# A change to a kernel

A Trainium2 kernel in Tile. Each change is traced through the code before it is run; then its result is given, and at the end why.

## The inputs

From the reference program:

~~~python
D_MODEL = 1024
BATCH = 1
SEQ = 256
DEPTH = 2
N_MIXERS = 2
POOL_WINDOWS = (2, 4, 8, 16)
N_POOL_GROUPS = len(POOL_WINDOWS)
POOL_GROUP_DIM = D_MODEL // N_POOL_GROUPS
HEAD_DIM = 64
N_HEADS = D_MODEL // HEAD_DIM
DIL_CONFIGS = ((128, 1), (512, 4), (2048, 16))
N_DIL_GROUPS = len(DIL_CONFIGS)
ATTN_WIDTH = N_HEADS * HEAD_DIM
QKV_WIDTH = N_DIL_GROUPS * 3 * ATTN_WIDTH
D_FF = 2816
MACARON_WEIGHT = 0.5
ALPHA = (2.0 * DEPTH) ** 0.25
BETA = (8.0 * DEPTH) ** -0.25
LN_EPS = 1e-5
MASK_VALUE = -1e30
kernel_name = "hybrid_pool_dilated_attn_macaron_deepnorm"
_drawn_inputs = setup_inputs
def setup_inputs(seed: int = 0) -> dict:
    key = jax.random.key(seed)
    ks = jax.random.split(key, 16)
    n_pool = (DEPTH + 1) // 2
    n_attn = DEPTH // 2
    f32 = jnp.float32
    def nrm(k, shape, scale):
        return jax.random.normal(k, shape, f32) * scale
    return {
        "x": jax.random.normal(ks[0], (BATCH, SEQ, D_MODEL), f32),
        "ffn1_w_gate": nrm(ks[1], (DEPTH, D_MODEL, D_FF), D_MODEL ** -0.5),
        "ffn1_w_up": nrm(ks[2], (DEPTH, D_MODEL, D_FF), D_MODEL ** -0.5),
        "ffn1_w_down": nrm(ks[3], (DEPTH, D_FF, D_MODEL), BETA * D_FF ** -0.5),
        "ffn2_w_gate": nrm(ks[4], (DEPTH, D_MODEL, D_FF), D_MODEL ** -0.5),
        "ffn2_w_up": nrm(ks[5], (DEPTH, D_MODEL, D_FF), D_MODEL ** -0.5),
        "ffn2_w_down": nrm(ks[6], (DEPTH, D_FF, D_MODEL), BETA * D_FF ** -0.5),
        "ln_gain": 1.0 + nrm(ks[7], (DEPTH, 3, D_MODEL), 0.02),
        "ln_bias": nrm(ks[8], (DEPTH, 3, D_MODEL), 0.02),
        "pool_w_in": nrm(ks[9], (n_pool, D_MODEL, D_MODEL), D_MODEL ** -0.5),
        "pool_w_group": nrm(ks[10], (n_pool, N_POOL_GROUPS, POOL_GROUP_DIM, POOL_GROUP_DIM),
                            POOL_GROUP_DIM ** -0.5),
        "pool_scale": 1.0 + nrm(ks[11], (n_pool, D_MODEL), 0.1),
        "pool_w_out": nrm(ks[12], (n_pool, D_MODEL, D_MODEL), BETA * D_MODEL ** -0.5),
        "attn_w_qkv": nrm(ks[13], (n_attn, D_MODEL, QKV_WIDTH), D_MODEL ** -0.5),
        "attn_w_out": nrm(ks[14], (n_attn, ATTN_WIDTH, D_MODEL), BETA * ATTN_WIDTH ** -0.5),
    }
def setup_inputs(seed=0):
    import zlib
    import numpy as np
    out = dict(_drawn_inputs(seed))
    spreads = {}
    factors = {}
    for name, (base, spread) in spreads.items():
        noise = np.random.default_rng([zlib.crc32(name.encode()), seed]).standard_normal(out[name].shape)
        drawn = base * np.exp(spread * noise) if base else spread * noise
        out[name] = jnp.asarray(drawn.astype(out[name].dtype))
    for name, factor in factors.items():
        out[name] = (out[name] * factor).astype(out[name].dtype)
    return out
~~~

## The kernel

This version passes the check below.

~~~python
import math
from contextlib import ExitStack, contextmanager
import numpy as np
import concourse.bass as bass
import concourse.tile as tile
from concourse import mybir
from concourse._compat import with_exitstack
F32 = mybir.dt.float32
F32R = mybir.dt.float32r
AF = mybir.ActivationFunctionType
ALU = mybir.AluOpType
AX = mybir.AxisListType
PSUM = bass.MemoryType.PSUM
P = 128
D = 1024
S = 256
DEPTH = 2
KT = D // P
D_FF = 2816
NFF = D_FF // P
N_HEADS = 16
HEAD_DIM = 64
N_GROUPS = 3
N_PAIRS = N_HEADS // 2
POOL_WINDOWS = (2, 4, 8, 16)
ALPHA = (2.0 * DEPTH) ** 0.25
LN_EPS = 1e-5
QSCALE = HEAD_DIM ** -0.5
FAR = 1e31
N_TOKEN_MAJOR = 3
N_HELD = 6
N_RAW = 3
AT_PROJ = (KT, KT + 1)
N_EARLY = 0
def _alibi(h):
    return 2.0 ** (-8.0 * (h + 1) / (N_GROUPS * N_HEADS))
@with_exitstack
def tile_trunk(ctx: ExitStack, tc: tile.TileContext, x, x_t, ffn_gu, ffn_d, ln_p, pool_in, pool_group,
               pool_scale, pool_out, attn_qk, attn_v, attn_out, ident_c, dist_c, qscale_c,
               window_c, out):
    nc = tc.nc
    const = ctx.enter_context(tc.tile_pool(name="const", bufs=1))
    wpool = ctx.enter_context(tc.tile_pool(name="wpool", bufs=4))
    xpool = ctx.enter_context(tc.tile_pool(name="xpool", bufs=1))
    lnpool = ctx.enter_context(tc.tile_pool(name="lnpool", bufs=2))
    small = ctx.enter_context(tc.tile_pool(name="small", bufs=4))
    psum = ctx.enter_context(tc.tile_pool(name="psum", bufs=2, space=PSUM))
    def bank(tag):
        return psum.tile([P, 512], F32, tag=tag, name=tag, bufs=4 if tag == "acc" else 2)
    def banks():
        return [bank("acc") for _ in range(2)]
    ident = const.tile([P, P], F32, name="ident")
    neg_half = const.tile([P, 1], F32, name="neg_half")
    nc.vector.memset(neg_half, -0.5)
    def split(hi, lo, src, scale=None):
        if scale is None:
            return (nc.scalar.copy(out=hi, in_=src),
                    nc.vector.tensor_tensor(out=lo, in0=src, in1=hi.bitcast(F32), op=ALU.subtract))
        return (nc.scalar.activation(out=hi, in_=src, func=AF.Copy, scale=scale),
                nc.vector.scalar_tensor_tensor(out=lo, in0=src, scalar=scale, in1=hi.bitcast(F32),
                                               op0=ALU.mult, op1=ALU.subtract))
    @contextmanager
    def behind(instructions):
        with ExitStack() as bctx:
            for ins in instructions or ():
                bctx.enter_context(tc.issue_after(ins.ins))
            yield
    def load_unit(src, pool=None, tag="w", n=2048, cuts=1):
        pool = pool or wpool
        both = pool.tile([P, 2, 2048], F32R, tag=tag, name=tag)
        hi, lo = both[:, 0], both[:, 1]
        half = n // 2
        for i in range(2):
            raw = wpool.tile([P, 1024], F32, tag="raw", name="raw", bufs=N_RAW)
            for j in range(cuts):
                r = slice(j * half // cuts, (j + 1) * half // cuts)
                s = slice(i * half + r.start, i * half + r.stop)
                nc.sync.dma_start(out=raw[:, r], in_=src[:, s])
                split(hi[:, s], lo[:, s], raw[:, r])
        return hi, lo
    def mm3(o, lhs, rhs, first, last):
        (lh, ll), (rh, rl) = lhs, rhs
        nc.tensor.matmul(o, lhsT=lh, rhs=rh, start=first, stop=False)
        nc.tensor.matmul(o, lhsT=lh, rhs=rl, start=False, stop=False)
        nc.tensor.matmul(o, lhsT=ll, rhs=rh, start=False, stop=last)
    def ln_params(i):
        gb = lnpool.tile([P, 2, D], F32, tag="gb", name="gb", bufs=1)
        nc.sync.dma_start(out=gb, in_=ln_p[i:i + 1].broadcast_to([P, 2, D]))
        return gb
    def new_xT():
        return (xpool.tile([P, KT, S], F32R, tag="xTh", name="xTh"),
                xpool.tile([P, KT, S], F32R, tag="xTl", name="xTl"))
    def transpose_x(y, xT, tt, b):
        ts = slice(tt * P, (tt + 1) * P)
        bs = slice(b * 4, (b + 1) * 4)
        tr = bank("tr").rearrange("p (k t) -> p k t", k=4)
        for k in range(4):
            c = b * 4 + k
            nc.tensor.transpose(tr[:, k, :], y[:, c * P:(c + 1) * P], ident)
        return split(xT[0][:, bs, ts], xT[1][:, bs, ts], tr)
    def layer_norm(acc, weight, before, gb):
        y = lnpool.tile([P, D], F32, tag="y", name="y", bufs=4)
        least = min(a.shape[1] for a in acc)
        stats = small.tile([P, 4, 6], F32, tag="stats", name="stats", bufs=2)
        pieces = []
        at = 0
        for a in acc:
            s = slice(at, at + a.shape[1])
            pieces.append(s)
            nc.vector.scalar_tensor_tensor(out=y[:, s], in0=before[:, s], scalar=ALPHA / weight, in1=a,
                                           op0=ALU.mult, op1=ALU.add)
            for c in range(s.start, s.stop, least):
                nc.vector.bn_stats(out=stats[:, c // least, :], in_=y[:, c:c + least])
            at = s.stop
        mv = small.tile([P, 2], F32, tag="mv", name="mv")
        nc.vector.bn_aggr(out=mv, in_=stats[:, :D // least])
        ve = small.tile([P, 1], F32, tag="ve", name="ve")
        nc.vector.tensor_scalar_add(ve, mv[:, 1:2], LN_EPS / weight ** 2)
        rstd = small.tile([P, 1], F32, tag="rstd", name="rstd")
        nc.gpsimd.tensor_tensor(out=rstd, in0=ve, in1=neg_half, op=ALU.pow)
        for s in pieces:
            nc.vector.scalar_tensor_tensor(out=y[:, s], in0=y[:, s], scalar=mv[:, 0:1], in1=gb[:, 0, s],
                                           op0=ALU.subtract, op1=ALU.mult)
        for s in pieces:
            nc.vector.scalar_tensor_tensor(out=y[:, s], in0=y[:, s], scalar=rstd, in1=gb[:, 1, s],
                                           op0=ALU.mult, op1=ALU.add)
        return y, pieces
    def finish(steps, weight, before, gb, at, prefetch, early):
        xT = new_xT()
        ahead = [load() for load in prefetch[:early]]
        run = steps(0)
        acc = next(run)
        for _ in run:
            pass
        ys = [layer_norm(acc, weight, before[0], gb)[0]]
        ahead += [load() for load in prefetch[early:]]
        run = steps(1)
        acc = next(run)
        for n, _ in enumerate(run):
            for b in range(2):
                if n == at[b]:
                    transpose_x(ys[0], xT, 0, b)
        ys.append(layer_norm(acc, weight, before[1], gb)[0])
        return xT, ys, [lambda b=b: transpose_x(ys[1], xT, 1, b) for b in range(2)], ahead
    def finish_last(steps, weight, before, gb):
        for tt in range(2):
            run = steps(tt)
            acc = next(run)
            for _ in run:
                pass
            y, pieces = layer_norm(acc, weight, before[tt], gb)
            for s in pieces:
                nc.sync.dma_start(out=out[tt * P:(tt + 1) * P, s], in_=y[:, s])
    def ffn_pools():
        fctx = ExitStack()
        return fctx, [fctx.enter_context(tc.tile_pool(name=n, bufs=b, reuse_waits="tile"))
                      for n, b in (("hpool", 2), ("dpool", 3))]
    def ffn_first(i, *pool):
        return [lambda f=f: load_unit(ffn_gu[i, f], *pool) for f in range(N_TOKEN_MAJOR)]
    def ffn(i, n_ln, xT, ys, second, pools, units=None, prefetch=None):
        first, last = units is None, prefetch is None
        fctx, (hpool, dpool) = pools
        with fctx:
            last_place = fctx.enter_context(tc.tile_pool(name="dlast", bufs=1, side="right", reuse_waits="tile"))
            xh, xl = xT
            hT = {}
            dw = {}
            ends = None
            n_major = 0 if first else N_TOKEN_MAJOR
            def gate(ps_g, ps_u, out):
                nc.scalar.activation(out=out, in_=ps_g, func=AF.Silu)
                nc.vector.tensor_tensor(out=out, in0=out, in1=ps_u, op=ALU.mult)
            def down_unit(f):
                if f % 2 == 1:
                    with behind(ends):
                        dw[f // 2] = load_unit(ffn_d[i, f // 2], last_place if f // 2 % 4 == 0 else dpool, "d")
            if n_major:
                hmh = hpool.tile([P, n_major, S], F32R, name="hmh", bufs=1)
                hml = hpool.tile([P, n_major, S], F32R, name="hml", bufs=1)
                for f in range(n_major):
                    hT[f] = (hmh[:, f], hml[:, f])
                hm = [hpool.tile([P, n_major * P], F32, tag="hm", name="hm") for _ in range(2)]
                def major(tt, f):
                    ts = slice(tt * P, (tt + 1) * P)
                    wh, wl = units[f]
                    ps = bank("mm")
                    for k in range(KT):
                        ks = slice(k * 256, (k + 1) * 256)
                        mm3(ps[:, :256], (xh[:, k, ts], xl[:, k, ts]), (wh[:, ks], wl[:, ks]),
                            k == 0, k == KT - 1)
                    gate(ps[:, :P], ps[:, P:2 * P], hm[tt][:, f * P:(f + 1) * P])
                def major_T(tt):
                    tr = bank("tr")[:, :n_major * P]
                    for f in range(n_major):
                        fs = slice(f * P, (f + 1) * P)
                        nc.tensor.transpose(tr[:, fs], hm[tt][:, fs], ident)
                    ts = slice(tt * P, (tt + 1) * P)
                    split(hmh[:, :, ts], hml[:, :, ts], tr.rearrange("p (f t) -> p f t", f=n_major))
                for f in range(n_major):
                    major(0, f)
                    if f == n_major - 2:
                        second[0]()
                        ends = second[1]()
                for f in range(n_major):
                    major(1, f)
                    if f == 0:
                        major_T(0)
            acc = [banks() for _ in range(2)]
            if last:
                acc[1] = [acc[1][0], acc[1][1][:, :256], bank("tr")[:, :256]]
            def down(f, tt, j):
                hh, hl = hT[f]
                wh, wl = dw[f // 2]
                ts = slice(tt * P, (tt + 1) * P)
                n = acc[tt][j].shape[1]
                at = (f % 2) * D + sum(a.shape[1] for a in acc[tt][:j])
                mm3(acc[tt][j], (hh[:, ts], hl[:, ts]), (wh[:, at:at + n], wl[:, at:at + n]), f == 0, f == NFF - 1)
            done = 0
            for f in range(NFF):
                if f >= n_major:
                    if first and f == 0:
                        wh, wl = load_first(xT)
                    else:
                        with behind(ends):
                            wh, wl = load_unit(ffn_gu[i, f], cuts=2 if first and f == 1 else 1)
                    whv = wh.rearrange("p (k m n) -> p k m n", k=KT, m=2)
                    wlv = wl.rearrange("p (k m n) -> p k m n", k=KT, m=2)
                    if first and f == 0:
                        parts = [bank("mm")[:, :S] for _ in range(2)]
                        order = [(m, k) for k in range(KT) for m in range(2)]
                    else:
                        ps = bank("mm")
                        parts = [ps[:, :S], ps[:, S:]]
                        order = [(m, k) for m in range(2) for k in range(KT)]
                    for m, k in order:
                        mm3(parts[m], (whv[:, k, m], wlv[:, k, m]), (xh[:, k], xl[:, k]), k == 0, k == KT - 1)
                        if n_major and f == n_major and (m, k) == (1, KT // 2 - 1):
                            major_T(1)
                    hT[f] = (hpool.tile([P, S], F32R, tag="hTh", name="hTh", bufs=N_HELD + 1),
                             hpool.tile([P, S], F32R, tag="hTl", name="hTl", bufs=N_HELD + 1))
                    h = hpool.tile([P, S], F32, tag="h", name="h")
                    gate(*parts, h)
                    split(hT[f][0], hT[f][1], h)
                down_unit(f)
                if f == 6:
                    gb = ln_params(n_ln)
                    if first:
                        load_x(ys)
                while n_major <= f and done < min(f, NFF - N_HELD):
                    for tt in range(2):
                        for j in range(len(acc[tt])):
                            down(done, tt, j)
                    done += 1
            def steps(tt):
                yield acc[tt]
                for j in range(len(acc[tt])):
                    for f in range(NFF - N_HELD, NFF):
                        down(f, tt, j)
                        yield
            if last:
                return finish_last(steps, 0.5, ys, gb)
            return finish(steps, 0.5, ys, gb, (N_HELD, N_HELD + 1), prefetch, len(prefetch))
    def project_out(units, lhs, i, ys, early, prefetch):
        w = [load_unit(units[u]) for u in range(4)]
        gb = ln_params(i)
        def steps(tt):
            ts = slice(tt * P, (tt + 1) * P)
            acc = banks()
            yield acc
            for ks in ([range(early), range(early, KT)] if tt == 0 else [range(KT)]):
                for j in range(2):
                    for k in ks:
                        wh, wl = w[k // 2]
                        lh, ll = lhs[k]
                        s = slice((k % 2) * D + j * 512, (k % 2) * D + (j + 1) * 512)
                        mm3(acc[j], (lh[:, ts], ll[:, ts]), (wh[:, s], wl[:, s]), k == 0, k == KT - 1)
                        yield
        return finish(steps, 1.0, ys, gb, AT_PROJ, prefetch, N_EARLY)
    def pool_mixer(xT, second, w):
        yctx = ExitStack()
        yp = yctx.enter_context(tc.tile_pool(name="yp", bufs=1, side="right", reuse_waits="tile"))
        yT = [(yp.tile([P, S], F32R, name=f"yTh{e}"), yp.tile([P, S], F32R, name=f"yTl{e}")) for e in range(KT)]
        with ExitStack() as pctx:
            pp = pctx.enter_context(tc.tile_pool(name="pp", bufs=1, reuse_waits="tile"))
            xh, xl = xT
            uh = pp.tile([P, 2, D], F32R, name="uh")
            ul = pp.tile([P, 2, D], F32R, name="ul")
            for tt in range(2):
                ts = slice(tt * P, (tt + 1) * P)
                acc = banks()
                for j in range(2):
                    for k in range(KT):
                        wh, wl = w[k // 2]
                        s = slice((k % 2) * D + j * 512, (k % 2) * D + (j + 1) * 512)
                        mm3(acc[j], (xh[:, k, ts], xl[:, k, ts]), (wh[:, s], wl[:, s]), k == 0, k == KT - 1)
                        if tt == 0 and j == 1 and k in (1, 2):
                            second[k - 1]()
                    s = slice(j * 512, (j + 1) * 512)
                    split(uh[:, tt, s], ul[:, tt, s], acc[j])
            scale = pp.tile([P, KT], F32, name="scale")
            nc.sync.dma_start(out=scale, in_=pool_scale)
            win = load_unit(window_c)
            gw = [t.rearrange("p (g c e) -> p g c e", g=4, c=2) for t in load_unit(pool_group)]
            def pooled(g):
                ps = bank("mm")
                for c in range(2):
                    cs = slice((2 * g + c) * P, (2 * g + c + 1) * P)
                    for tt in range(2):
                        ws = slice((4 * tt + g) * S, (4 * tt + g + 1) * S)
                        mm3(ps[:, c * S:(c + 1) * S], (uh[:, tt, cs], ul[:, tt, cs]),
                            (win[0][:, ws], win[1][:, ws]), tt == 0, tt == 1)
                mh = pp.tile([P, 2 * S], F32R, tag="mh", name="mh", bufs=2)
                ml = pp.tile([P, 2 * S], F32R, tag="ml", name="ml", bufs=2)
                split(mh, ml, ps)
                return mh, ml
            def grouped(g, m):
                ps = bank("tr")
                for e in range(2):
                    es = slice(e * P, (e + 1) * P)
                    for c in range(2):
                        cs = slice(c * S, (c + 1) * S)
                        mm3(ps[:, e * S:(e + 1) * S], (gw[0][:, g, c, es], gw[1][:, g, c, es]),
                            (m[0][:, cs], m[1][:, cs]), c == 0, c == 1)
                ks = [2 * g + e for e in range(2)]
                for e, k in enumerate(ks):
                    nc.scalar.activation(out=yT[k][0], in_=ps[:, e * S:(e + 1) * S], func=AF.Copy,
                                         scale=scale[:, k:k + 1])
                for e, k in enumerate(ks):
                    nc.vector.scalar_tensor_tensor(out=yT[k][1], in0=ps[:, e * S:(e + 1) * S],
                                                   scalar=scale[:, k:k + 1], in1=yT[k][0].bitcast(F32),
                                                   op0=ALU.mult, op1=ALU.subtract)
            before = None
            for g in range(4):
                now = pooled(g)
                if before is not None:
                    grouped(g - 1, before)
                before = now
            grouped(3, before)
        return yctx, yT
    def attn_v_units(p):
        return [load_unit(attn_v[p, n], n=1536) for n in range(2)]
    def attention(xT, second, ahead):
        octx = ExitStack()
        op = octx.enter_context(tc.tile_pool(name="op", bufs=1, side="right", reuse_waits="tile"))
        oT = [(op.tile([P, S], F32R, name=f"oTh{p}"), op.tile([P, S], F32R, name=f"oTl{p}")) for p in range(N_PAIRS)]
        with ExitStack() as actx:
            ap = actx.enter_context(tc.tile_pool(name="ap", bufs=2, reuse_waits="tile"))
            xh, xl = xT
            dist = ap.tile([P, 2, 512], F32, name="dist", bufs=1)
            nc.sync.dma_start(out=dist, in_=dist_c)
            qscale = ap.tile([P, N_PAIRS], F32, name="qscale", bufs=1)
            nc.sync.dma_start(out=qscale, in_=qscale_c)
            NKB = 4
            kbs = []
            for n in range(NKB):
                kb = (ap.tile([P, 2, S], F32R, name=f"kbh{n}", bufs=1),
                      ap.tile([P, 2, S], F32R, name=f"kbl{n}", bufs=1))
                for t in kb:
                    nc.gpsimd.memset(t[0:64, 1, :].bitcast(F32), 0.0)
                    nc.gpsimd.memset(t[64:128, 0, :].bitcast(F32), 0.0)
                kbs.append(kb)
            v12s = []
            for n in range(2):
                t = ap.tile([P, 2, 2, 2, P], F32, name=f"v12_{n}", bufs=1)
                nc.gpsimd.memset(t[:, :, :, :, 64:128], 0.0)
                v12s.append(t)
            v0s = {}
            def values(p, wv, tt):
                v12 = v12s[p % 2]
                ts = slice(tt * P, (tt + 1) * P)
                ps = bank("mm")
                for k in range(KT):
                    wh, wl = wv[k // 4]
                    ks = slice((k % 4) * 384, (k % 4 + 1) * 384)
                    mm3(ps[:, :384], (xh[:, k, ts], xl[:, k, ts]), (wh[:, ks], wl[:, ks]), k == 0, k == KT - 1)
                v = ap.tile([P, 2, 2, 64], F32R, tag="v0", name="v0", bufs=4)
                split(v[:, :, 0, :], v[:, :, 1, :], ps[:, :P].rearrange("p (h e) -> p h e", h=2))
                v0s[p, tt] = v
                for g in range(2):
                    nc.scalar.copy(out=v12[:, tt, g, :, 0:64],
                                   in_=ps[:, P + g * P:P + (g + 1) * P].rearrange("p (h e) -> p h e", h=2))
            values(0, ahead[0], 0)
            values(1, ahead[1], 0)
            second[0]()
            second[1]()
            values(0, ahead[0], 1)
            values(1, ahead[1], 1)
            for p in range(N_PAIRS):
                if p > 1:
                    wv = attn_v_units(p)
                    for tt in range(2):
                        values(p, wv, tt)
                v0 = [v0s[p, tt] for tt in range(2)]
                v12 = v12s[p % 2]
                qs, ks_ = [], []
                for g in range(N_GROUPS):
                    wh, wl = load_unit(attn_qk[p, g])
                    whv = wh.rearrange("p (k m n) -> p k m n", k=KT, m=2)
                    wlv = wl.rearrange("p (k m n) -> p k m n", k=KT, m=2)
                    ps = [bank("mm"), bank("acc")]
                    for m in range(2):
                        for k in range(KT):
                            mm3(ps[m][:, :S], (whv[:, k, m], wlv[:, k, m]),
                                (xh[:, k], xl[:, k]), k == 0, k == KT - 1)
                        if m == 0:
                            q = (ap.tile([P, S], F32R, tag="qh", name="qh", bufs=4),
                                 ap.tile([P, S], F32R, tag="ql", name="ql", bufs=4))
                            split(q[0], q[1], ps[0][:, :S], scale=qscale[:, p:p + 1])
                    kb = kbs[(p * N_GROUPS + g) % NKB]
                    rows = [slice(h * 64, (h + 1) * 64) for h in range(2)]
                    for h, r in enumerate(rows):
                        nc.scalar.copy(out=kb[0][r, h, :], in_=ps[1][r, :S])
                    for h, r in enumerate(rows):
                        nc.vector.tensor_tensor(out=kb[1][r, h, :], in0=ps[1][r, :S],
                                                in1=kb[0][r, h, :].bitcast(F32), op=ALU.subtract)
                    qs.append(q)
                    ks_.append(kb)
                ph = [(ap.tile([P, 2, S], F32R, tag="ph", name="ph", bufs=3),
                       ap.tile([P, 2, S], F32R, tag="pl", name="pl", bufs=3),
                       ap.tile([P, 2, 2, P], F32, tag="p12", name="p12", bufs=3)) for _ in range(2)]
                for tt in range(2):
                    ts = slice(tt * P, (tt + 1) * P)
                    sc = banks()
                    sb = sc[1].rearrange("p (h g k) -> p h g k", h=2, g=2)
                    mm3(sc[0], (qs[0][0][:, ts], qs[0][1][:, ts]),
                        tuple(t.rearrange("p h k -> p (h k)") for t in ks_[0]), True, True)
                    for g in (1, 2):
                        mm3(sb[:, :, g - 1, :], (qs[g][0][:, ts], qs[g][1][:, ts]),
                            tuple(t[:, :, ts] for t in ks_[g]), True, True)
                    for h in range(2):
                        s = ap.tile([P, 512], F32, tag="s", name="s", bufs=4)
                        nm = FAR * 1e3
                        for b in range(2):
                            least = small.tile([P, 1], F32, tag="nm", name="nm", bufs=8)
                            bs = slice(b * 256, (b + 1) * 256)
                            nc.vector.tensor_tensor_reduce(
                                out=s[:, bs], in0=dist[:, tt, bs], in1=sc[b][:, h * 256:(h + 1) * 256],
                                scale=_alibi(2 * p + h), scalar=nm, op0=ALU.add, op1=ALU.min, accum_out=least)
                            nm = least
                        total = small.tile([P, 1], F32, tag="total", name="total")
                        nc.scalar.activation(out=s, in_=s, func=AF.Exp, bias=nm, scale=-1.0, accum_out=total)
                        inv = small.tile([P, 1], F32, tag="inv", name="inv")
                        nc.vector.reciprocal(out=inv, in_=total)
                        nc.vector.tensor_scalar_mul(s, s, inv)
                        tr = bank("tr").rearrange("p (n q) -> p n q", n=4)
                        for n in range(4):
                            nc.tensor.transpose(tr[:, n, :], s[:, n * P:(n + 1) * P], ident)
                        split(ph[h][0][:, :, ts], ph[h][1][:, :, ts], tr[:, 0:2, :])
                        nc.scalar.copy(out=ph[h][2][:, tt], in_=tr[:, 2:4, :])
                of = ap.tile([P, S], F32, tag="of", name="of")
                o = bank("tr").rearrange("p (h q) -> p h q", h=2)
                for h in range(2):
                    n = 0
                    for kt in range(2):
                        for part in range(2):
                            nc.tensor.matmul(o[:, h, :], lhsT=v0[kt][:, h].rearrange("p a e -> p (a e)"),
                                             rhs=ph[h][part][:, kt, :], start=n == 0, stop=False)
                            n += 1
                    for tt in range(2):
                        for g in range(2):
                            nc.tensor.matmul(o[:, h, tt * P:(tt + 1) * P], lhsT=v12[:, tt, g, h, :],
                                             rhs=ph[h][2][:, tt, g, :], start=False, stop=(tt, g) == (1, 1))
                rest = ap.tile([64, 2, S], F32, tag="rest", name="rest")
                nc.scalar.copy(out=rest, in_=o[64:128])
                for h in range(2):
                    nc.vector.tensor_tensor(out=of[h * 64:(h + 1) * 64, :], in0=o[0:64, h, :], in1=rest[:, h, :], op=ALU.add)
                split(oT[p][0], oT[p][1], of)
        return octx, oT
    def load_first(xT):
        both = wpool.tile([P, 2, 2048], F32R, tag="w", name="w")
        hi, lo = both[:, 0], both[:, 1]
        raw_x = [lnpool.tile([P, D], F32, tag="y", name="y", bufs=4) for _ in range(2)]
        raw_w = [wpool.tile([P, 1024], F32, tag="raw", name="raw", bufs=N_RAW) for _ in range(2)]
        at = 0
        for ks in (1, 1, 2, 2, 2):
            n = ks * 256
            r = slice(at % 1024, at % 1024 + n)
            s = slice(at, at + n)
            k = at // 256
            rx, rw = raw_x[at // 1024][:, r], raw_w[at // 1024][:, r]
            nc.sync.dma_start(out=rx, in_=x_t[:, s])
            nc.sync.dma_start(out=rw, in_=ffn_gu[0, 0][:, s])
            split(xT[0][:, k:k + ks], xT[1][:, k:k + ks], rx.rearrange("p (k t) -> p k t", k=ks))
            split(hi[:, s], lo[:, s], rw)
            at += n
        return hi, lo
    def load_x(ys):
        for tt in range(2):
            nc.sync.dma_start(out=ys[tt], in_=x[tt * P:(tt + 1) * P, :])
        nc.sync.dma_start(out=ident, in_=ident_c)
    nc.scalar.activation(out=neg_half, in_=neg_half, func=AF.Silu)
    nc.vector.memset(neg_half, -0.5)
    xT = new_xT()
    ys = [lnpool.tile([P, D], F32, tag="y", name="y", bufs=4) for _ in range(2)]
    xT, ys, second, ahead = ffn(0, 0, xT, ys, None, ffn_pools(),
                                prefetch=[lambda u=u: load_unit(pool_in[u]) for u in range(4)])
    held, lhs = pool_mixer(xT, second, ahead)
    pools = ffn_pools()
    xT, ys, second, ahead = project_out(pool_out, lhs, 1, ys, 6, ffn_first(1, pools[1][1], "d"))
    held.close()
    xT, ys, second, ahead = ffn(1, 2, xT, ys, second, pools, ahead, ffn_first(2))
    xT, ys, second, ahead = ffn(2, 3, xT, ys, second, ffn_pools(), ahead,
                                [lambda p=p: attn_v_units(p) for p in range(2)])
    held, lhs = attention(xT, second, ahead)
    pools = ffn_pools()
    xT, ys, second, ahead = project_out(attn_out, lhs, 4, ys, 7, ffn_first(3, pools[1][1], "d"))
    held.close()
    ffn(3, 5, xT, ys, second, pools, ahead)
def _order():
    return np.arange(S).reshape(16, 4, 4).transpose(2, 1, 0).reshape(-1)
def _constants():
    t = _order()
    ident = np.eye(P, dtype=np.float32)
    gap = np.abs(t[:, None] - t[None, :]).astype(np.float64)
    near = np.where(gap <= 64, gap, FAR)
    qscale = np.empty((P, N_PAIRS), np.float32)
    for h in range(N_HEADS):
        qscale[(h % 2) * 64:(h % 2 + 1) * 64, h // 2] = -QSCALE / _alibi(h)
    dist = np.empty((P, 2, 512), np.float32)
    for tt in range(2):
        r = slice(tt * P, (tt + 1) * P)
        dist[:, tt, :256] = near[r]
        for g, d in ((1, 4), (2, 16)):
            same = (t[r, None] - t[None, r]) % d == 0
            step = 2.0 ** (-8.0 * g / N_GROUPS)
            dist[:, tt, 128 + g * 128:256 + g * 128] = np.where(same, gap[r, r] * step, FAR)
    window = np.zeros((4, S, S), np.float32)
    for g, w in enumerate(POOL_WINDOWS):
        lo, hi = np.clip(t - w // 2, 0, S), np.clip(t + w // 2, 0, S)
        inside = (t[:, None] >= lo[None, :]) & (t[:, None] < hi[None, :])
        window[g] = inside / (hi - lo).astype(np.float64) - np.eye(S)
    window = window.reshape(4, 2, P, S).transpose(2, 1, 0, 3).reshape(P, 2048)
    return ident, dist, qscale, np.ascontiguousarray(window)
def _rows_in_pairs(w):
    lead, (k, n) = w.shape[:-2], w.shape[-2:]
    w = w.reshape(*lead, k // 256, 2, P, n)
    return np.ascontiguousarray(np.swapaxes(w, -3, -2)).reshape(*lead, k // 256, P, 2 * n)
def _layout(a):
    order = _order()
    x = np.ascontiguousarray(np.asarray(a["x"]).reshape(S, D)[order])
    gu, dn = [], []
    for i in range(DEPTH):
        for n in ("ffn1", "ffn2"):
            two = np.stack([a[f"{n}_w_gate"][i], a[f"{n}_w_up"][i]])
            two = two.reshape(2, KT, P, NFF, P).transpose(3, 2, 1, 0, 4)
            gu.append(two.reshape(NFF, P, KT * 2 * P))
            dn.append(_rows_in_pairs(a[f"{n}_w_down"][i]))
    ln = np.stack([a["ln_gain"].reshape(DEPTH * 3, D), a["ln_bias"].reshape(DEPTH * 3, D)], axis=1)
    group = a["pool_w_group"][0].reshape(4, 2, P, 256).transpose(2, 0, 1, 3).reshape(P, 2048)
    scale = a["pool_scale"][0].reshape(KT, P).T
    qkv = a["attn_w_qkv"][0].reshape(KT, P, N_GROUPS, 3, N_PAIRS, P)
    qk = qkv[:, :, :, :2].transpose(4, 2, 1, 0, 3, 5).reshape(N_PAIRS, N_GROUPS, P, KT * 2 * P)
    v = qkv[:, :, :, 2].reshape(2, 4, P, N_GROUPS, N_PAIRS, P).transpose(4, 0, 2, 1, 3, 5)
    v = v.reshape(N_PAIRS, 2, P, 4 * N_GROUPS * P)
    x_t = x.T.reshape(KT, P, S).transpose(1, 0, 2).reshape(P, KT * S)
    arrays = [x, x_t, np.stack(gu), np.stack(dn), ln, _rows_in_pairs(a["pool_w_in"][0]), group, scale,
              _rows_in_pairs(a["pool_w_out"][0]), qk, v, _rows_in_pairs(a["attn_w_out"][0]), *_constants()]
    return [np.ascontiguousarray(t) for t in arrays]
_NAMES = ["x", "x_t", "ffn_gu", "ffn_d", "ln_p", "pool_in", "pool_group", "pool_scale", "pool_out",
          "attn_qk", "attn_v", "attn_out", "ident", "dist", "qscale", "window"]
def kernel(**inputs):
    import concourse.bacc as _bacc
    from concourse.bass_utils import run_bass_kernel_spmd as _run
    nc = _bacc.Bacc("TRN2", target_bir_lowering=False, num_devices=1)
    arrays, args = {}, []
    for name, a in zip(_NAMES, _layout({k: np.asarray(v) for k, v in inputs.items()})):
        arrays[f"in_{name}_dram"] = a
        args.append(nc.dram_tensor(f"in_{name}_dram", a.shape, mybir.dt.from_np(a.dtype), kind="ExternalInput").ap())
    args.append(nc.dram_tensor("out_dram", (S, D), F32, kind="ExternalOutput").ap())
    with tile.TileContext(nc) as tc:
        tile_trunk(tc, *args)
    got = _run(nc, [arrays], core_ids=[0]).results[0]["out_dram"]
    result = np.empty((1, S, D), got.dtype)
    result[0, _order()] = got
    return result
~~~

## The check

Each version is built for the chip and then run in the instruction-level simulator with its race detector on. The run must end, and the outputs must be finite and agree with the reference within bounds. A version can fail by a data race, a semaphore race, a deadlock, NaN or inf, wrong values, a read of memory that it has not written, or a refusal by the build. The simulator fills memory that was never written with NaN and refuses most reads of bytes that still belong to an earlier tile. Tile gives a tile its slot at its first write; tiles of one tag take their slots in the order in which the code first writes them, while other ready work may be reordered; a deadlock over slots is found when the kernel is built. The race detector takes semaphore waits and drains, with what follows from them, as order. Queue order serves between TensorE's matmuls and transposes, except in the row-tile case below; on another engine it does not order a compute instruction's write after an earlier compute instruction's read, whatever the distance. It also counts as data races, when nothing orders them, two engines on one PSUM bank and 32-partition quadrant, reads included; two matmuls from different row tiles of one tiling mode into one bank and quadrant; and two Pool instructions in which different Q7 cores both read or both write the same 16 partitions, the cores being counted from each operand's start partition. A wait on an engine's compute instruction covers its earlier compute instructions. Most reads of SBUF or PSUM bytes last written under another tensor's name are refused, padding included.

## Change 1, to the kernel above

~~~diff
--- before.py
+++ after.py
@@ -265,7 +265,7 @@
         gb = ln_params(i)
         def steps(tt):
             ts = slice(tt * P, (tt + 1) * P)
-            acc = banks()
+            acc = [bank("mm") for _ in range(2)] if tt == 0 and early == 7 else banks()
             yield acc
             for ks in ([range(early), range(early, KT)] if tt == 0 else [range(KT)]):
                 for j in range(2):
@@ -350,7 +350,7 @@
             nc.sync.dma_start(out=dist, in_=dist_c)
             qscale = ap.tile([P, N_PAIRS], F32, name="qscale", bufs=1)
             nc.sync.dma_start(out=qscale, in_=qscale_c)
-            NKB = 4
+            NKB = 3
             kbs = []
             for n in range(NKB):
                 kb = (ap.tile([P, 2, S], F32R, name=f"kbh{n}", bufs=1),
@@ -359,6 +359,12 @@
                     nc.gpsimd.memset(t[0:64, 1, :].bitcast(F32), 0.0)
                     nc.gpsimd.memset(t[64:128, 0, :].bitcast(F32), 0.0)
                 kbs.append(kb)
+            q0ls = []
+            for n in range(2):
+                t = ap.tile([P, 2, S], F32R, name=f"q0l{n}", bufs=1)
+                nc.gpsimd.memset(t[64:128, 0, :].bitcast(F32), 0.0)
+                nc.gpsimd.memset(t[0:64, 1, :].bitcast(F32), 0.0)
+                q0ls.append(t)
             v12s = []
             for n in range(2):
                 t = ap.tile([P, 2, 2, 2, P], F32, name=f"v12_{n}", bufs=1)
@@ -393,6 +399,7 @@
                 v0 = [v0s[p, tt] for tt in range(2)]
                 v12 = v12s[p % 2]
                 qs, ks_ = [], []
+                rows = [slice(h * 64, (h + 1) * 64) for h in range(2)]
                 for g in range(N_GROUPS):
                     wh, wl = load_unit(attn_qk[p, g])
                     whv = wh.rearrange("p (k m n) -> p k m n", k=KT, m=2)
@@ -403,16 +410,32 @@
                             mm3(ps[m][:, :S], (whv[:, k, m], wlv[:, k, m]),
                                 (xh[:, k], xl[:, k]), k == 0, k == KT - 1)
                         if m == 0:
-                            q = (ap.tile([P, S], F32R, tag="qh", name="qh", bufs=4),
-                                 ap.tile([P, S], F32R, tag="ql", name="ql", bufs=4))
-                            split(q[0], q[1], ps[0][:, :S], scale=qscale[:, p:p + 1])
-                    kb = kbs[(p * N_GROUPS + g) % NKB]
-                    rows = [slice(h * 64, (h + 1) * 64) for h in range(2)]
+                            if g == 0:
+                                ql = q0ls[p % 2]
+                                qh = ap.tile([P, 2, S], F32R, tag="qh0", name="qh0", bufs=2)
+                                for h, r in enumerate(rows):
+                                    nc.scalar.activation(out=qh[r, h], in_=ps[0][r, :S], func=AF.Copy,
+                                                         scale=qscale[r, p:p + 1])
+                                for h, r in enumerate(rows):
+                                    nc.vector.scalar_tensor_tensor(
+                                        out=ql[r, h], in0=ps[0][r, :S], scalar=qscale[r, p:p + 1],
+                                        in1=qh[r, h].bitcast(F32), op0=ALU.mult, op1=ALU.subtract)
+                                for h, r in enumerate(rows):
+                                    nc.scalar.copy(out=qh[rows[1 - h], h], in_=qh[r, h].bitcast(F32))
+                            else:
+                                qh = ap.tile([P, S], F32R, tag="qh", name="qh", bufs=2)
+                                ql = ap.tile([P, S], F32R, tag="ql", name="ql", bufs=2)
+                                split(qh, ql, ps[0][:, :S], scale=qscale[:, p:p + 1])
+                    if g == 0:
+                        kb = (ap.tile([P, 2, S], F32R, tag="k0", name="k0", bufs=2),) * 2
+                    else:
+                        kb = kbs[(p * 2 + g - 1) % NKB]
                     for h, r in enumerate(rows):
                         nc.scalar.copy(out=kb[0][r, h, :], in_=ps[1][r, :S])
                     for h, r in enumerate(rows):
-                        nc.vector.tensor_tensor(out=kb[1][r, h, :], in0=ps[1][r, :S],
+                        nc.vector.tensor_tensor(out=kb[1][rows[1 - h] if g == 0 else r, h, :], in0=ps[1][r, :S],
                                                 in1=kb[0][r, h, :].bitcast(F32), op=ALU.subtract)
+                    q = (qh, ql)
                     qs.append(q)
                     ks_.append(kb)
                 ph = [(ap.tile([P, 2, S], F32R, tag="ph", name="ph", bufs=3),
@@ -422,8 +445,11 @@
                     ts = slice(tt * P, (tt + 1) * P)
                     sc = banks()
                     sb = sc[1].rearrange("p (h g k) -> p h g k", h=2, g=2)
-                    mm3(sc[0], (qs[0][0][:, ts], qs[0][1][:, ts]),
-                        tuple(t.rearrange("p h k -> p (h k)") for t in ks_[0]), True, True)
+                    k0 = ks_[0][0]
+                    for h in range(2):
+                        o = sc[0][:, h * 256:(h + 1) * 256]
+                        nc.tensor.matmul(o, lhsT=qs[0][0][:, h, ts], rhs=k0[:, h], start=True, stop=False)
+                        nc.tensor.matmul(o, lhsT=qs[0][1][:, h, ts], rhs=k0[:, h], start=False, stop=True)
                     for g in (1, 2):
                         mm3(sb[:, :, g - 1, :], (qs[g][0][:, ts], qs[g][1][:, ts]),
                             tuple(t[:, :, ts] for t in ks_[g]), True, True)
@@ -460,7 +486,7 @@
                         for g in range(2):
                             nc.tensor.matmul(o[:, h, tt * P:(tt + 1) * P], lhsT=v12[:, tt, g, h, :],
                                              rhs=ph[h][2][:, tt, g, :], start=False, stop=(tt, g) == (1, 1))
-                rest = ap.tile([64, 2, S], F32, tag="rest", name="rest")
+                rest = ap.tile([64, 2, S], F32, tag="rest", name="rest", bufs=1)
                 nc.scalar.copy(out=rest, in_=o[64:128])
                 for h in range(2):
                     nc.vector.tensor_tensor(out=of[h * 64:(h + 1) * 64, :], in0=o[0:64, h, :], in1=rest[:, h, :], op=ALU.add)
~~~

### Trace

1. The hunks, in order.
- `project_out`: for `early == 7` (the attention projection) and `tt == 0`, the accumulators come from tag "mm" (2 slots) instead of "acc".
- `NKB` 4 to 3: three zero-padded `kb` pairs.
- New `q0ls`: two [128,2,256] F32R tiles, off-diagonal halves memset on GpSimd.
- `rows` moves above the `g` loop.
- For g == 0: `qh` [128,2,256] tag "qh0" (2 slots), `ql` from `q0ls`, a ScalarE copy across partition halves, and `kb` one tile "k0" (2 slots) holding both hi and lo. For g = 1, 2: "qh"/"ql" go from 4 slots to 2, and the index is `(p * 2 + g - 1) % NKB`.
- Group-0 scores: two matmuls per head into `sc[0][:, h*256:(h+1)*256]`.
- `rest` gets `bufs=1`.

2. Who writes "qh0" before the matmul reads it? For h=0, `rows[0]` = 0:64. The activation writes qh[0:64,0] = hi(q0·scale), and the copy writes qh[64:128,0] from it. For h=1, qh[64:128,1] = hi(q1) is written, then qh[0:64,1] is copied from it. All four quarters are written under this name. The copied values are already F32R-rounded, so the second rounding changes nothing. The copy reads what ScalarE wrote just before; this is a read after write on one tile through ordinary access patterns, which Tile orders with a semaphore.

3. Who writes "k0"? `nc.scalar.copy(out=kb[0][r, h, :])` fills [0:64,0] with hi(k0) and [64:128,1] with hi(k1). The VectorE op writes `kb[1][rows[1 - h], h, :]`: [64:128,0] = lo(k0) and [0:64,1] = lo(k1). Its `in1` is `kb[0][r, h]`, the hi part, disjoint from the output. All four quarters are covered, so no memset is needed.

4. Is `ql` complete? The memsets clear [64:128,0] and [0:64,1]; the `scalar_tensor_tensor` writes [0:64,0] and [64:128,1]. The zero halves are never overwritten, for any p. `q0ls[p % 2]` is rewritten at p+2, after the score matmuls of p in program order, a write after read across engines on one tile.

5. Arithmetic for h=0. First matmul: the contraction over 128 rows gives qhi·khi (rows 0:64) + qhi·klo (rows 64:128). Second: qlo·khi (rows 0:64) + 0·klo. These are the three terms of `mm3`. For h=1: rows 0:64 give qhi1·klo1, rows 64:128 give qhi1·khi1; the second matmul gives 0·klo1 + qlo1·khi1. The output is [128 queries, 256 keys] at columns h*256, the layout that `sc[b][:, h * 256:(h + 1) * 256]` reads. The scale `qscale[r, p:p+1]` holds head 2p+h on rows r, as `_constants` fills it.

6. Two groups in one bank. Order: h=0 start, h=0 accumulate, h=1 start, h=1 accumulate. The Trainium skill, "PSUM — Partial Sum Buffer", says a first matmul clears the written-bits of the whole bank but not the data, and that matmuls complete in program order. The start for h=1 comes after h=0 has ended, so columns 0:256 keep their sums. Every matmul uses all 128 rows from partition 0: one row tile. The name `o` is reassigned at `o = bank("tr")` before the PV matmuls.

7. Are partition-shifted operands legal? The VectorE op reads PSUM [r] and SBUF [r], both at one start, and writes to the other half. The Trainium skill, "VectorE: DVE Perf Modes", restricts start partitions among SBUF inputs; here there is one SBUF input and one PSUM input. In the `ql` op the SBUF inputs `qscale[r]` and `qh[r, h]` both start at r. A shift of 64 on VectorE output is exercised by `of[64:128]` written from `o[0:64]`, and on ScalarE by `rest` copied from `o[64:128]`. The new directions are VectorE 64→0 and ScalarE 0→64, both quadrant-aligned with 64 partitions. All outputs read by matmuls are F32R; the memsets go through `.bitcast(F32)` as for `kbs`. The Trainium skill does not say more on ScalarE shifts; a small build risk stays.

8. PSUM engine conflicts. `ps[0]` is read by two ScalarE activations, then two VectorE ops. VectorE h=0 reads quadrants 0-1 and ScalarE h=1 quadrants 2-3: different quadrants. VectorE h reads `qh[r, h]`, so it waits on the ScalarE read of the same quadrants. `ps[1]` has the same chain through `kb[0][r, h]`.

9. `kbs` indices: p=0 uses 0, 1; p=1 uses 2, 0; p=2 uses 1, 2; p=7 uses 14%3=2, 15%3=0. Within a pair the two are distinct. A tile reused at p+1 is written after the scores of p in program order, and only its diagonal halves are written, so the zeros persist.

10. Slots for "qh"/"ql": two live per p (g=1, 2) against 2 slots. At p+1, g=1 needs the slot released by the score matmuls of p at tt=1. Those matmuls need `sc` from "acc" and nothing from p+1. Could p+1 hold "acc" first? Tiles of one tag are first written in code order, so both `sc` pairs of p precede the `bank("acc")` of p+1. A blocked split at p+1 holds "mm" slots, which the remainder of p does not use. No cycle forms. "qh0" and "k0" have one live per p with 2 slots. `rest` with one slot waits only for the two adds of the previous p, which depend on earlier work.

11. "mm" accumulators in `project_out`. Both slots are needed: acc[0] and acc[1] accumulate k=0..6, then k=7, which needs `oT[7]`. Earlier "mm" tiles, the last being p=7 g=2 `ps[0]`, are first written before these; their release needs the q split, whose slot depends on the scores of p=6 only. The path to `oT[7]` uses "acc" and "tr", not "mm". The groups sit in separate banks with start at k=0 and stop at k=7. The next "mm" users, `major` in ffn 3, wait for `layer_norm` of tt=0, which needs only acc, `gb` and `ys`. The four `w` units use the 4 "w" slots once the qk units are released by their matmuls. PSUM stays at 4+2+2 banks.

12. SBUF in `ap`, KiB per partition. Removed: one `kb` pair 4, "qh"/"ql" 8→4 saves 4, `rest` 4→2 saves 2; total 10. Added: `q0ls` 4, "qh0" 4, "k0" 4; total 12. Net growth is 2 KiB. Approximate total: wpool 64+12, xpool 16, lnpool 24, `op` 16, const and small under 2; `ap`: dist 4, kbs 12, new 12, v12 8, v0 4, q 4, ph/pl/p12 18, s 8, of 2, rest 2, about 74. The sum is about 208, close to the limit. In bytes: 65536+12288+16384+24576+16384 = 135168; `ap` 75776+32 = 75808; const 544; small: stats 192, mv/ve/rstd/total/inv 5×4×32 = 640, nm 256, giving 1088. The total is 212608. The Trainium skill, "SBUF — State Buffer", gives about 208 KiB = 212992 usable. The margin is 384 bytes, subject to exact padding and reserve, which the printed lines do not show.

13. Weighing. No race, deadlock, unwritten read or wrong term was found. The largest risk is a build refusal for space, with 384 bytes to spare by this count; partition shifts are second. The riskiest new access is the matmul read of all of `k0[:, h]`, closed by `out=kb[1][rows[1 - h] if g == 0 else r, h, :]`. The forecast is a pass.

Verdict before the run: it passes the check (chance of passing: 72 in 100).

### Result

The version passed the check.

## Why change 1 passed

A near version failed with a data race:

~~~text
PsumBankConflict: PSUM bank conflict (core 0): PE WRITE(acc_6699) and the earlier PE WRITE(acc_6699) both use PSUM bank 1, partitions 0-31, and nothing orders them: the earlier instruction is PE instruction #4566 and engine PE is only synchronized with PE instructions through #4468. PSUM collision: two Tensor Engine matmuls from different row tiles (stationary operands at SBUF partitions 0 and 64, tiling mode 64x128) write the same PSUM bank quadrant (partitions 0-127 and 0-127) without ordering. The PE array runs different row tiles of one tiling mode concurrently; on trn2 this is NRT error 1004 (PSUM_COLLISION) at 4 or more fp32 columns per matmul and silently wrong sums at 1-2 columns.
[cut]
~~~

From that version to this one:

~~~diff
--- before.py
+++ after.py
@@ -360,4 +360,10 @@
                     nc.gpsimd.memset(t[64:128, 0, :].bitcast(F32), 0.0)
                 kbs.append(kb)
+            q0ls = []
+            for n in range(2):
+                t = ap.tile([P, 2, S], F32R, name=f"q0l{n}", bufs=1)
+                nc.gpsimd.memset(t[64:128, 0, :].bitcast(F32), 0.0)
+                nc.gpsimd.memset(t[0:64, 1, :].bitcast(F32), 0.0)
+                q0ls.append(t)
             v12s = []
             for n in range(2):
@@ -405,6 +411,6 @@
                                 (xh[:, k], xl[:, k]), k == 0, k == KT - 1)
                         if m == 0:
-                            ql = ap.tile([P, S], F32R, tag="ql", name="ql", bufs=4)
                             if g == 0:
+                                ql = q0ls[p % 2]
                                 qh = ap.tile([P, 2, S], F32R, tag="qh0", name="qh0", bufs=2)
                                 for h, r in enumerate(rows):
@@ -413,10 +419,11 @@
                                 for h, r in enumerate(rows):
                                     nc.vector.scalar_tensor_tensor(
-                                        out=ql[r], in0=ps[0][r, :S], scalar=qscale[r, p:p + 1],
+                                        out=ql[r, h], in0=ps[0][r, :S], scalar=qscale[r, p:p + 1],
                                         in1=qh[r, h].bitcast(F32), op0=ALU.mult, op1=ALU.subtract)
                                 for h, r in enumerate(rows):
                                     nc.scalar.copy(out=qh[rows[1 - h], h], in_=qh[r, h].bitcast(F32))
                             else:
-                                qh = ap.tile([P, S], F32R, tag="qh", name="qh", bufs=3)
+                                qh = ap.tile([P, S], F32R, tag="qh", name="qh", bufs=2)
+                                ql = ap.tile([P, S], F32R, tag="ql", name="ql", bufs=2)
                                 split(qh, ql, ps[0][:, :S], scale=qscale[:, p:p + 1])
                     if g == 0:
@@ -440,8 +447,8 @@
                     sb = sc[1].rearrange("p (h g k) -> p h g k", h=2, g=2)
                     k0 = ks_[0][0]
-                    for h, r in enumerate(rows):
+                    for h in range(2):
                         o = sc[0][:, h * 256:(h + 1) * 256]
                         nc.tensor.matmul(o, lhsT=qs[0][0][:, h, ts], rhs=k0[:, h], start=True, stop=False)
-                        nc.tensor.matmul(o, lhsT=qs[0][1][r, ts], rhs=k0[r, h], start=False, stop=True)
+                        nc.tensor.matmul(o, lhsT=qs[0][1][:, h, ts], rhs=k0[:, h], start=False, stop=True)
                     for g in (1, 2):
                         mm3(sb[:, :, g - 1, :], (qs[g][0][:, ts], qs[g][1][:, ts]),
~~~

The most fragile place is the pair of group-0 score matmuls per head, since both heads write one bank, `sc[0]`. Here the low term is `lhsT=qs[0][1][:, h, ts], rhs=k0[:, h]`: all 128 rows from partition 0, like the high term, so queue order serves. That form is right only because the two `q0ls` memsets clear `t[64:128, 0, :]` and `t[0:64, 1, :]`, so the lo(k) half of `k0` meets zeros.

The near version used `lhsT=qs[0][1][r, ts], rhs=k0[r, h]`: 64 rows from partition 0 for h=0 and from partition 64 for h=1. Both write partitions 0-127 of one bank, at columns 0:256 and 256:512. The message reports stationary operands at SBUF partitions 0 and 64, tiling mode 64x128, both writing `acc_6699`; the message gives no source lines, but these two low-term matmuls are the only ones with 64-row operands that write an "acc" tile, so they are the reported pair; the high-term matmul of h=1 stands between them. The rule is in the message and in the Trainium skill, "PSUM — Partial Sum Buffer": matmuls from different row tiles of one tiling mode must not write one bank and quadrant unsynchronised, and disjoint columns do not separate them. The two agree. The kernel before the change avoided this with zero-padded `kbs` and 128-row operands. Behaviour on the chip: not run.

The trace in hindsight. Step 6 decided it: every score matmul uses 128 rows from partition 0, one row tile, with the zero halves of step 4 keeping the sum right. The sums of step 12 hold on a recount: "const 544" is `ident` at 512 bytes and `neg_half` at 32, and 135168, 75808, 1088 and the total 212608 are right; the figure that rested on a guess is the 384-byte margin, built on an approximate usable size and unprinted padding. The result settles the space doubt of step 12 and, for the build and simulator only, the partition-shift doubt of step 7.

To carry over. When a change packs heads into partition halves, check the start partition and row count of every matmul that writes a shared PSUM bank and quadrant: 64-row operands of one tiling mode from partitions 0 and 64 collide there when nothing orders them, while 128-row operands with written zero halves stay in one row tile.
